# A change to a kernel

A Trainium2 kernel in raw Bass. Each change is traced through the code before it is run; then its result is given, and at the end why.

## The inputs

From the reference program:

~~~python
D_MODEL = 1024
BATCH = 1
SEQ = 256
DEPTH = 2
N_MEM = 256
N_A_LAYERS = DEPTH // 2
N_B_LAYERS = DEPTH - N_A_LAYERS
QBLOCK = 128
TOK_HEADS = 12
HEAD_DIM = 64
MEM_HEADS = 4
MEM_HEAD_DIM = 64
TOK_WIDTH = TOK_HEADS * HEAD_DIM
MEM_WIDTH = MEM_HEADS * MEM_HEAD_DIM
MIX_WIDTH = TOK_WIDTH + MEM_WIDTH
MLA_Q_RANK = 256
MLA_KV_RANK = 128
MLA_NOPE = 64
MLA_ROPE = 32
MLA_V = HEAD_DIM
ROPE_THETA = 10000.0
MLA_IN = MLA_Q_RANK + MLA_KV_RANK + MLA_ROPE + MEM_WIDTH
NSA_GROUPS = 2
NSA_HPG = TOK_HEADS // NSA_GROUPS
NSA_BRANCHES = 3
CMP_LEN = 32
CMP_STRIDE = 16
CMP_HIDDEN = 256
SEL_LEN = 64
SEL_TOPK = 16
WINDOW = 512
NSA_IN = TOK_WIDTH + TOK_HEADS * NSA_BRANCHES + MEM_WIDTH
NSA_KV = NSA_BRANCHES * 2 * NSA_GROUPS * HEAD_DIM
D_FF = 2816
DN_ALPHA = (2 * DEPTH) ** 0.25
DN_BETA = (8 * DEPTH) ** -0.25
LN_EPS = 1e-5
RMS_EPS = 1e-6
NEG = -1e30
FORCE_BONUS = 1e4
N_MIXERS = 2
N_A_LAYERS_2 = (DEPTH + N_MIXERS - 1) // N_MIXERS
N_B_LAYERS_2 = DEPTH // N_MIXERS
def setup_inputs(seed=0):
    out = dict(first_inputs(seed))
    for name, value in second_inputs(seed + 1).items():
        if name != "x":
            out[name + "_2"] = value
    return out
def setup_inputs(seed=0):
    import zlib
    import numpy as np
    out = dict(_drawn_inputs(seed))
    spreads = {}
    factors = {'mla_q_norm_g': 8.0,
     'mla_kv_norm_g': 8.0,
     'cmp_pos': 3.388,
     'cmp_b1': 8.0,
     'norm_g_2': 3.07,
     'hg_norm_g_2': 8.0,
     'lru_b_a_2': 50.492,
     'lru_b_x_2': 36.223,
     'final_g_2': 8.694,
     'lru_conv_b_2': 3.328}
    for name, (base, spread) in spreads.items():
        noise = np.random.default_rng([zlib.crc32(name.encode()), seed]).standard_normal(out[name].shape)
        drawn = base * np.exp(spread * noise) if base else spread * noise
        out[name] = __import__('jax').numpy.asarray(drawn.astype(out[name].dtype))
    for name, factor in factors.items():
        out[name] = (out[name] * factor).astype(out[name].dtype)
    return out
~~~

## The kernel

This version passes the check below. Parts that the changes do not touch are left out, as marked.

~~~python
import math
from contextlib import ExitStack
import numpy as np
import concourse.bass as bass
from concourse import mybir
F32 = mybir.dt.float32
U32 = mybir.dt.uint32
BF16 = mybir.dt.bfloat16
R32 = mybir.dt.float32r
ALU = mybir.AluOpType
ACT = mybir.ActivationFunctionType
AXIS = mybir.AxisListType
P = 128
T = 256
DM = 1024
KC = DM // P
TT = T // P
DEPTH = 2
D_FF = 2816
FT = D_FF // P
HEADS, HD = 12, 64
# ... lines 22 to 24 left out
CMP_LEN, CMP_STRIDE, CMP_HIDDEN = 32, 16, 256
N_CMP = (T - CMP_LEN) // CMP_STRIDE + 1
# ... lines 27 to 30 left out
PEER_HEADS, NKEYS, TOPK = 8, 128, 16
# ... lines 32 to 36 left out
PIECE = 2048
SLOTS = 6
HALF = PIECE // 2
LINE = 32
APART = 8
TILE_SLOTS = 6
Q_TILES = 2 * PEER_HEADS
U_TILES = Q_TILES
V_TILES = Q_TILES + NKEYS
LAYER_TILES = Q_TILES + 2 * NKEYS
N_TILES = DEPTH * LAYER_TILES
AHEAD = 3
# ... lines 49 to 56 left out
def piece_base(name):
    at = 0
    for part, n in STREAM:
        if part == name:
            return at
        at += n
    raise KeyError(name)
SPLIT = (("out0", 0, 4), ("out1", 0, 4), ("hg_out", 0, 4), ("lru_out", 1, 4))
def split_count(name, i, b):
    before = 0
    for part, first, end in SPLIT:
# ... lines 68 to 71 left out
PIECES_BEFORE = [piece_base("lru_in"), N_PIECES]
def columns(parts):
    at, where = 0, {}
# ... lines 75 to 86 left out
CMP_PITCH = 16
MEM_FILL = {1: (0, 6), 2: (6, 11), 3: (11, 16), 5: (16, 20), 6: (20, 24), 7: (24, 28), 8: (28, 32)}
GATE_PIECES = [0, 1, 2, 4]
LATE_PIECES = [3, 5, 6]
# ... lines 91 to 96 stand in the diff
LAYER_NORMS = 6
def turned(i):
    return i if i < LAYER_NORMS - 1 else i - 1
# ... lines 100 to 106 left out
class Chain:
# ... lines 108 to 113 left out
    def wait(self, n=None):
        self.engine.wait_ge(self.sem, self.n if n is None else n)
def build(nc, stream, tiles_in, keys_in, ada_in, c_in, xT_in, rows_in, tables_in, final_in, params_in, consts_in, attn_in,
          masks_in, out):
    ctx = ExitStack()
    with ctx:
# ... lines 120 to 122 left out
        def S(name):
            if name not in semaphores:
                semaphores[name] = ctx.enter_context(nc.semaphore(name))
            return semaphores[name]
        ring = sb("ring", [P, SLOTS, PIECE])
        ring_at = nc.sbuf_base - 4 * SLOTS * PIECE
        ring_low = nc.alloc_sbuf_tensor_at("ring_low", [P, SLOTS, PIECE], F32,
# ... lines 130 to 134 left out
        hT = sb("hT", [P, KC, T])
        out_rows = hT[:, :, :].rearrange("p (t c) w -> p t (c w)", t=TT)
        expert_src_low = nc.alloc_sbuf_tensor_at("expert_src_low", [P, KC, T], F32,
                                                 offset=nc.sbuf_base - 4 * KC * T)
        gated = sb("gated", [P, 4, T])
        hidden = sb("hidden", [P, 4, T])
        expert_src_high = nc.alloc_sbuf_tensor_at("expert_src_high", [P, KC, T], F32,
# ... lines 142 to 192 left out
        hid_high = parts.take(4, T)
# ... lines 194 to 200 left out
        tile_high = dense.take(AHEAD, HALF)
# ... lines 202 to 265 left out
        Y = [ctx.enter_context(nc.psum_tensor(f"gather{i}", [P, 512], F32)) for i in range(4)]
        B = [ctx.enter_context(nc.psum_tensor(f"turn{i}", [P, 512], F32)) for i in range(4)]
        piece_loaded = [S(f"piece_loaded{i}") for i in range(SLOTS)]
        piece_done = S("piece_done")
        tile_loaded = [S(f"tile_loaded{i}") for i in range(TILE_SLOTS)]
        tile_done = S("tile_done")
        def mm(out, lhsT, rhs, start, stop):
            return nc.tensor.matmul(out, lhsT, rhs, start=start, stop=stop, skip_group_check=True)
        def arrive(pe, q, turns=0):
            pe.wait_ge(piece_loaded[q % SLOTS], 16 * (q // SLOTS + 1) + 16 * turns)
        def slot(q, *shape):
            v = ring[:, q % SLOTS, :]
            if len(shape) == 2:
                return v[:, 0:shape[0] * shape[1]].rearrange("p (a b) -> p a b", b=shape[1])
            return v[:, 0:math.prod(shape)].rearrange("p (a b c) -> p a b c", b=shape[1], c=shape[2])
        def low_mm(bank, q, b, k, start, stop):
            wl = ring_low[:, q % SLOTS, b * HALF + k * P:b * HALF + (k + 1) * P].bitcast(R32)
            return mm(bank[:, 0:T], wl, src_high[:, k, :].bitcast(R32), start, stop)
        def pair_mm(bank, i, b, k, start, stop):
            wh = w_high[:, 2 * (i % 2) + b, k * P:(k + 1) * P].bitcast(R32)
# ... lines 286 to 291 left out
        def split_home(name, i, b):
            if name in ("out0", "out1"):
                words = out_first if i == 0 else out_rest[:, i - 1, :]
            elif name == "hg_out":
                return hg_high[2 * i + b][:, :]
            else:
# ... lines 298 to 309 stand in the diff
            end = PIECES_BEFORE[l]
            return end - 1 - (end - 1 - home) % SLOTS
        def tile_words(t, memory=ring):
            return memory[:, tile_home(t), t % 2 * HALF:(t % 2 + 1) * HALF]
        def tile_mm(out, t, k, high, low, start, stop):
            cols = slice(k * P, (k + 1) * P)
            wh = tile_high[:, t % AHEAD, cols].bitcast(R32)
            wl = tile_words(t, ring_low)[:, cols].bitcast(R32)
            xh, xl = high.bitcast(R32), low.bitcast(R32)
            mm(out, wh, xh, start, False)
            mm(out, wh, xl, False, False)
            return mm(out, wl, xh, False, stop)
        def project_pair(q, bank, src, ready=None):
            w = slot(q, 2, KC, P)
            for f in range(2):
                for k in range(KC):
                    if f == 0 and ready is not None:
                        ready(k)
                    last = mm(bank[:, f * T:(f + 1) * T], w[:, f, k, :], src[:, k, :], k == 0, k == KC - 1)
            return last
# ... lines 330 to 339 stand in the diff
            n = 4 * (e - LAYER_NORMS) + k % 4 + 1
            return (S("first_v"), n) if k < 4 else (S("first_s"), KC * LAYER_NORMS + n)
# ... lines 342 to 350 left out
        def _(sp):
            def load(q, s):
                sp.dma_start(ring[:, s, :], stream[q]).then_inc(piece_loaded[s], 16)
            sp.dma_start(hT[:, :, :], xT_in).then_inc(S("x_loaded"), 16)
# ... lines 355 to 360 left out
            with sp.Fori(1, rounds) as i:
                for s in range(SLOTS):
                    sp.wait_ge(piece_done, i * SLOTS + (s + 1 - SLOTS))
                    load(i * SLOTS + s, s)
            for q in range(rounds * SLOTS, PIECES_BEFORE[0]):
                sp.wait_ge(piece_done, q - SLOTS + 1)
                load(q, q % SLOTS)
            def load_tile(t, turns=0):
                sp.dma_start(tile_words(t), tiles_in[t + TILE_SLOTS * turns])\
                    .then_inc(tile_loaded[tile_slot(t)], 16)
            def experts(l):
                t0 = LAYER_TILES * l
                end = PIECES_BEFORE[l]
# ... lines 374 to 492 left out
        pr.at = BEFORE * T
# ... lines 494 to 508 left out
        def _(pe):
# ... lines 510 to 534 stand in the diff
                    last = nc.tensor.transpose(B[k // 4][:, k % 4 * P:(k % 4 + 1) * P],
                                               mod[:, at + k:at + k + 1].to_broadcast([P, P]), identity)
                last.then_inc(S("gates_spread"), 1)
            def ffn(m):
                q0 = piece_base(f"ffn{m}")
                t0 = FT * m
                w0 = part_base(m)
                def half(i, b, turns):
                    pe.wait_ge(S("low_ready"), w0 + 2 * i + b + 1 + 12 * turns)
                def up(i, n, turns=0):
                    for f in range(2):
                        half(i, f, turns)
                        if n >= 2:
                            pe.wait_ge(S("halves_summed"), 2 * (t0 + n - 2) + f + 1 + 8 * turns)
                        for k in range(KC):
                            last = split_mm(B[2 * (n % 2) + f], q0 + i, i, f, k)
                        last.then_inc(*((S("half_used"), 1) if f == 0 else (piece_done, 1)))
                def up_first():
                    def rest(f, k, first):
                        return low_mm(B[f], q0, f, k, first and k == 0, not first and k == KC - 1)
                    def both(f, k, first):
                        return pair_mm(B[f], 0, f, k, first and k == 0, not first and k == KC - 1)
                    if m == 0:
                        pe.wait_ge(S("source_ready"), KC)
                        for f in range(2):
                            pe.wait_ge(S("high_ready"), w0 + f + 1)
                            for k in range(KC):
                                both(f, k, True)
                        for f in range(2):
                            half(0, f, 0)
                            for k in range(KC):
# ... lines 566 to 583 stand in the diff
                    wl = ring_low[:, (q0 + i) % SLOTS, j * HALF:(j + 1) * HALF][:, cols].bitcast(R32)
                    hid = (hid_high if high else hid_low)[:, (n + j) % 4, tt * P:(tt + 1) * P].bitcast(R32)
                    out = Y[2 * tt + b][:, :]
                    last = mm(out, hid, wh, first, False)
                    return mm(out, hid, wl, False, False) if high else last
                def down(i, n, tile, turns=0, first=False):
                    for j in range(2):
# ... lines 591 to 596 left out
                        last.then_inc(*((S("half_used"), 1) if j == 0 else (piece_done, 1)))
# ... lines 598 to 643 left out
                def ready(k):
                    pe.wait_ge(S("mix_low"), PAIRS * m + k + 1)
# ... lines 646 to 668 left out
            def attend(m):
# ... lines 670 to 690 left out
                for n in range(len(us) + 4):
# ... lines 692 to 725 left out
                    if n >= 4:
# ... lines 727 to 733 left out
                        for r, half in enumerate(u["halves"]):
                            first = u["kind"] == "mla" or (r == 0 and u["tt"] != 1)
# ... lines 736 to 742 left out
            def ready_for(m, kind):
# ... lines 744 to 746 left out
                    return [("mem_ready", 2 * (m + 1))]
# ... lines 748 to 756 stand in the diff
                mm(B[3][:, T:2 * T], mean_mat, c_sq[:, 2, :], True, True).then_inc(S("latent_sums"), 1)
                mem_kv(0, 0, 4 * KC)
                q0 = piece_base("mla_up")
# ... lines 760 to 762 left out
                for i in range(6):
                    bank = B[i % 4]
# ... lines 765 to 787 left out
                for i in range(4):
# ... lines 789 to 791 left out
                              True, True)
# ... lines 793 to 801 stand in the diff
                    arrive(pe, q0 + i)
                    w = slot(q0 + i, 8, T)
# ... lines 804 to 838 left out
                                  w[:, 2, k * HD:(k + 1) * HD], k == 0, k == 1)
# ... lines 840 to 853 stand in the diff
                        for s in range(TT):
                            last = nc.tensor.transpose(Y[0][:, s * 64:s * 64 + HEADS * 3], gates_wide[:, s * P:(s + 1) * P],
# ... lines 856 to 861 stand in the diff
                    h = 2 * i + b
                    wh = hin_high[h % 4][:, k * P:(k + 1) * P].bitcast(R32)
# ... lines 864 to 870 stand in the diff
                    last.then_inc(*((S("half_used"), 1) if b == 0 else (piece_done, 1)))
# ... lines 872 to 881 stand in the diff
                    for b in range(2):
                        pe.wait_ge(S("low_ready"), part_base(4) + 2 * i + b + 1)
                        for k in range(KC):
                            last = product(i, b, k)
# ... lines 886 to 941 left out
            def out_by_source(name, src, src_low, ready, bank_free=None, native=0, tail=3):
# ... lines 943 to 948 left out
                def product(k, n):
                    out, tok, cols = Y[n][:, :], slice(n // 2 * P, (n // 2 + 1) * P), slice(n % 2 * 512, (n % 2 + 1) * 512)
                    if k < native:
                        return mm(out, src[:, k, tok], slot(q0 + k // 2, 2, DM)[:, k % 2, cols], k == 0, k == KC - 1)
                    xh, xl = expert_src_high[:, k, tok].bitcast(R32), src_low[:, k, tok].bitcast(R32)
                    wh = split_home(name, k // 2, k % 2)[:, cols].bitcast(R32)
                    wl = split_half(name, k // 2, k % 2, ring_low)[:, cols].bitcast(R32)
                    mm(out, xh, wh, k == 0, False)
                    mm(out, xh, wl, False, False)
                    return mm(out, xl, wh, False, k == KC - 1)
# ... lines 959 to 967 left out
                for n in range(4):
                    for k in range(KC - tail, KC):
# ... lines 970 to 972 left out
                        last = product(k, n)
                        if n == 3 and k % 2 == 1:
                            last.then_inc(piece_done, 1)
                    if n < 3:
# ... lines 977 to 987 stand in the diff
                    w = slot(q0 + GATE_PIECES[i], 8, 2, P)
                    for f in range(8):
                        n = 4 * i + f // 2
                        bank = B[n % 4]
# ... lines 992 to 1001 left out
                def late(j):
                    q = q0 + LATE_PIECES[j]
                    arrive(pe, q)
                    project_pair(q, Y[j], hT).then_inc(piece_done, 1)
# ... lines 1006 to 1015 left out
                keep_going(B[2], 14)
# ... lines 1017 to 1022 stand in the diff
                e0 = NKEYS * l
                g0 = N_GROUPS * l
                def scores(h):
# ... lines 1026 to 1030 left out
                    for j in range(4):
                        tt, hp = j // 2, 2 * h + j % 2
                        last = mm(Y[h % 4][:, j * P:(j + 1) * P], peer_qT[:, hp, tt * P:(tt + 1) * P],
# ... lines 1034 to 1053 stand in the diff
                    project(u0 + n, B[n % 3][:, 0:T], turns)
                def gates(j, turns=0):
# ... lines 1056 to 1062 left out
                def down_mm(n, tt, b, high, first=False):
                    t = v0 + n
                    cols = slice(b * HALF // 2, (b + 1) * HALF // 2)
                    vh = tile_high[:, t % AHEAD, cols].bitcast(R32)
                    vl = tile_words(t, ring_low)[:, cols].bitcast(R32)
                    hid = (expert_high if high else expert_low)[:, n % 4, tt * P:(tt + 1) * P].bitcast(R32)
                    out = Y[2 * tt + b][:, :]
# ... lines 1070 to 1076 stand in the diff
                    for tt in range(TT):
                        for b in range(2):
                            down_mm(n, tt, b, True, first)
                            last = down_mm(n, tt, b, False)
                    last.then_inc(tile_done, 1)
                def down_last():
# ... lines 1083 to 1093 left out
                    for b in range(2):
                        for n in range(NKEYS - 3, NKEYS):
                            last = passes(n, 1, b)
                            if b == 1:
                                last.then_inc(tile_done, 1)
# ... lines 1099 to 1141 left out
                down_last()
            pe.wait_ge(S("x_loaded"), 16)
# ... lines 1144 to 1172 stand in the diff
            def run(out, in_, func, **kw):
                return nc.scalar.activation(out, in_, func, **kw)
            def evacuate(i, tt, columns):
                for k in columns:
                    act.wait_ge(S("rows_turned"), turn_count(turned(i), tt, k))
                    run(hT[:, k, tt * P:(tt + 1) * P], turn_home(tt, k), ACT.Identity,
                        bias=offset_of(i, k), scale=gain_of(i, k)).then_inc(S(("first_s", "input_s")[tt]), 1)
# ... lines 1180 to 1236 left out
            def source_high(norm, src_high=src_high):
                def chunk(k):
                    if norm is not None:
                        e = turned(norm)
                        act.wait_ge(*first_tile(e, k))
                        act.wait_ge(S(("input_v", "input_s")[k // 4]), KC // 2 * e + k % 4 + 1)
                    run(src_high[:, k, :].bitcast(R32), hT[:, k, :], ACT.Copy).then_inc(S("source_high"), 1)
                return chunk
# ... lines 1245 to 1251 stand in the diff
                run(hin_high[h % 4][:, :].bitcast(R32), ring[:, q % SLOTS, b * HALF:(b + 1) * HALF], ACT.Copy)\
                    .then_inc(S("high_ready"), 1)
            def take_gate_rows(r):
                act.wait_ge(S("gates_spread"), r + 1)
# ... lines 1256 to 1271 stand in the diff
                    .then_inc(S("split_high"), 1)
# ... lines 1273 to 1288 stand in the diff
                        weight_high(q0 + i + 2, i, 1, turns)
                if m < ADA_STAGES:
                    act.wait_ge(S("c_loaded"), 16 * (m + 1))
                    run(c_row, c_row, ACT.Silu).then_inc(S("c_ready"), 1)
# ... lines 1293 to 1306 left out
            def mem_keys(m):
                act.wait_ge(piece_done, piece_base(f"mem{m}") + 1)
                run(k_mem[:, :, :], Y[1][:, :], ACT.Copy).then_inc(S("mem_ready"), 1)
            def mem_values(m):
                act.wait_ge(piece_done, piece_base(f"mem{m}") + 3)
                run(v_mem[:, :, :], Y[2][:, :], ACT.Copy).then_inc(S("mem_ready"), 1)
# ... lines 1313 to 1585 left out
            def peer(l):
                t0 = LAYER_TILES * l
                u0, v0 = t0 + U_TILES, t0 + V_TILES
                e0 = NKEYS * l
                g0 = N_GROUPS * l
                def high(t, turns=0):
                    act.wait_ge(tile_loaded[tile_slot(t)], 16 * tile_turn(t) + 32 * turns)
                    run(tile_high[:, t % AHEAD, :].bitcast(R32), tile_words(t), ACT.Copy)\
                        .then_inc(S("tile_high"), 1)
                def done(t, turns=0):
                    act.wait_ge(tile_done, t + 1 + 12 * turns)
# ... lines 1597 to 1626 left out
                def down(n, turns=0):
                    if n + AHEAD >= NKEYS:
                        return
                    done(v0 + n, turns)
                    if n + AHEAD < NKEYS:
                        high(v0 + n + AHEAD, turns)
# ... lines 1633 to 1640 stand in the diff
                for h in range(8):
                    for f in range(2):
                        t = t0 + 2 * h + f
                        done(t)
# ... lines 1645 to 1654 left out
                for n in range(48, BEFORE):
# ... lines 1656 to 1659 left out
                    if n == BEFORE - 3:
                        for j in range(3):
                            act.wait_ge(S("choices_turned"), 3 * l + j + 1)
                            run(keyed[:, j, :], Y[j][:, 0:T], ACT.Copy).then_inc(S("keyed_ready"), 1)
# ... lines 1664 to 1691 left out
            attend(1)
# ... lines 1693 to 1700 stand in the diff
            rms_norm(8)
# ... lines 1702 to 1705 left out
        def _(dve):
# ... lines 1707 to 1710 left out
            def evacuate_first(i, k):
                dve.wait_ge(S("rows_turned"), turn_count(turned(i), 0, k))
                V.tensor_scalar(hT[:, k, 0:P], turn_home(0, k), gain_of(i, k), offset_of(i, k), ALU.mult, ALU.add)\
                    .then_inc(S("first_v"), 1)
            def evacuate(i, after=None):
                for k in range(4):
                    dve.wait_ge(S("rows_turned"), turn_count(turned(i), 1, k))
                    V.tensor_scalar(hT[:, k, P:T], turn_home(1, k), gain_of(i, k), offset_of(i, k), ALU.mult, ALU.add)\
                        .then_inc(S("input_v"), 1)
                    if after is not None and k >= 1:
                        after(k - 1)
                if after is not None:
                    for k in range(3, KC):
                        after(k)
            def split_low(name, i, b):
                dve.wait_ge(S("split_high"), split_count(name, i, b))
                V.tensor_tensor(split_half(name, i, b, ring_low).bitcast(R32), split_half(name, i, b, ring),
                                split_home(name, i, b), ALU.subtract).then_inc(S("split_low"), 1)
            def half(b):
                return slice(b * DM // 2, (b + 1) * DM // 2)
            def layer_stat(i, tt, b, ready):
                dve.wait_ge(*ready[2 * tt + b])
# ... lines 1733 to 1745 left out
            def layer_norm(i, ready, after=None):
                for tt in range(TT):
# ... lines 1748 to 1751 left out
                    for b in range(2):
                        V.tensor_scalar(n_rows[:, tt, half(b)], n_rows[:, tt, half(b)], moments[:, tt, 0:1],
                                        inverse[:, tt:tt + 1], ALU.subtract, ALU.mult).then_inc(S("normed"), 1)
# ... lines 1755 to 1839 left out
            def output(tt, b):
                V.scalar_tensor_tensor(out_rows[:, tt, half(b)], x_rows[:, tt, half(b)], rms_inverse[:, tt:tt + 1],
# ... lines 1842 to 1847 stand in the diff
                return chunk
            def hin_rest(h):
                i, b = divmod(h, 2)
                s, cols = (piece_base("hg_in") + i) % SLOTS, slice(b * HALF, (b + 1) * HALF)
                dve.wait_ge(S("high_ready"), part_base(4) + h + 1)
                V.tensor_tensor(ring_low[:, s, cols].bitcast(R32), ring[:, s, cols], hin_high[h % 4][:, :],
                                ALU.subtract).then_inc(S("low_ready"), 1)
            def weight_low(stage, q, i, b, turns=0, loop=6):
                cols = slice(b * HALF, (b + 1) * HALF)
                dve.wait_ge(S("high_ready"), part_base(stage) + 2 * i + b + 1 + 2 * loop * turns)
                V.tensor_tensor(ring_low[:, q % SLOTS, cols].bitcast(R32), ring[:, q % SLOTS, cols],
# ... lines 1859 to 1865 stand in the diff
                V.tensor_copy(hid_high[:, n4, :].bitcast(R32), hidden[:, n4, :]).then_inc(S(high), 1)
                dve.wait_ge(S(high), n + 1)
                V.tensor_tensor(hid_low[:, n4, :].bitcast(R32), hidden[:, n4, :], hid_high[:, n4, :],
                                ALU.subtract).then_inc(S(ready), 1)
            def ffn(m):
# ... lines 1871 to 1876 left out
                def step(i, n, turns=0):
                    if m < ADA_STAGES:
                        ada_sum(i, turns)
                    if i + 2 < FFN_PIECES:
                        weight_low(m, q0 + i + 2, i + 2, 0, turns)
# ... lines 1882 to 1893 stand in the diff
                                               gated[:, n % 4, :], ALU.mult, ALU.mult)\
                            .then_inc(S("hidden_full"), 1)
                        hidden_parts(n % 4, tile, "hidden_full", "hidden_high", "hidden_ready")
                    if i + 2 < FFN_PIECES:
# ... lines 1898 to 1907 left out
            def mla():
# ... lines 1909 to 1931 left out
                for i in range(6):
                    bank = B[i % 4][:, :].rearrange("p (a t) -> p a t", t=T)
# ... lines 1934 to 2217 left out
            def lru():
# ... lines 2219 to 2280 left out
                for k in range(2, KC):
                    split_low("lru_out", k // 2, k % 2)
                    dve.wait_ge(S("out_high"), KC + k - 1)
                    V.tensor_tensor(lru_low[:, k, :].bitcast(R32), lru_out[:, k, :], expert_src_high[:, k, :],
                                    ALU.subtract).then_inc(S("out_low"), 1)
            class Lows:
# ... lines 2287 to 2293 stand in the diff
                    while self.t < t:
                        self.low(self.t)
                        self.t += 1
                def share(self, n):
                    self.owed += n
                    self.until(self.t + int(self.owed))
                    self.owed -= int(self.owed)
            def top16(rows, spare, top, index, n, lows):
# ... lines 2302 to 2310 left out
                each(lambda r: V.max_index(index(r)[:, 8:16], top(r)[:, 8:16], spare(r)))
            def peer(l):
                t0 = LAYER_TILES * l
# ... lines 2314 to 2320 stand in the diff
                lows.until(t0 + 6)
                for h in range(8):
# ... lines 2323 to 2459 left out
            nsa()
            attend(1)
# ... lines 2462 to 2469 stand in the diff
            rms_norm(8, 1, expert_ends(0))
            lru()
# ... lines 2472 to 2474 left out
        def _(pool):
# ... lines 2476 to 2481 left out
            def update_step(i, s):
                tt = s // 2
                if s == 0:
                    pool.wait_ge(S("table_loaded"), 16 * (i + 1))
                    pool.wait_ge(*((S("input_v"), 4 * (i + 1)) if i not in (1, 4) else
# ... lines 2487 to 2497 left out
            def update_rows(i):
                for s in range(4):
# ... lines 2500 to 2506 stand in the diff
                load(m, 0, 0)
# ... lines 2508 to 2510 left out
                done = 0
                if m == 1:
# ... lines 2513 to 2517 left out
                    done = 8
# ... lines 2519 to 2543 left out
    half = ROPE // 2
# ... lines 2545 to 2548 left out
        at = ATTN[name]
# ... lines 2550 to 2569 left out
    rows, cols = w.shape
# ... lines 2571 to 2590 left out
        gate, up = tiles(w_gu[:, :D_FF]), tiles(w_gu[:, D_FF:])
# ... lines 2592 to 2688 left out
~~~

## The check

Each version is built for the chip and then run in the instruction-level simulator with its race detector on. The run must end, and the outputs must be finite and agree with the reference within bounds. A version can fail by a data race, a semaphore race, a deadlock, NaN or inf, wrong values, a read of memory that it has not written, or a refusal by the build. The simulator fills memory that was never written with NaN and refuses most reads of bytes that still belong to an earlier tile.

## Change 1, to the kernel above

~~~diff
--- before.py
+++ after.py
@@ -91,6 +91,7 @@
 HG_LEVELS = [64, 32, 16, 8, 4, 2, 1, 0]
 N_MASKS = len(HG_LEVELS) * P
 FFN_PIECES = 33
+WHOLE = (1, 3, 4)
 ADA_TILES = 12 * KC
 ADA_STAGES = 3
 ADA_PER_STAGE = ADA_TILES // ADA_STAGES
@@ -298,12 +299,14 @@
                 words = lru_high[i - 1]
             return words[:, b * HALF:(b + 1) * HALF]
         def part_base(stage):
-            return 2 * FFN_PIECES * stage
+            return 2 * FFN_PIECES * stage - sum(s <= stage for s in WHOLE)
         def tile_slot(t):
             return t % LAYER_TILES % TILE_SLOTS
         def tile_turn(t):
             s = tile_slot(t)
             return t // LAYER_TILES * len(range(s, LAYER_TILES, TILE_SLOTS)) + t % LAYER_TILES // TILE_SLOTS + 1
+        def split_tile(t):
+            return t - t // LAYER_TILES
         def tile_home(t):
             return (tile_slot(t) // 2 + t // LAYER_TILES) % (TILE_SLOTS // 2)
         def last_piece(l, home):
@@ -330,10 +333,12 @@
         def turn_home(tt, k):
             bank = B[3] if tt == 1 and k < 2 else Y[2 * tt + k // 4]
             return bank[:, k % 4 * P:(k % 4 + 1) * P]
-        FILLERS = [(0, 11), (0, 8), (0, 8), (0, 8), (0, 8), (31, 3), (6, 11), (5, 11), (3, 11)]
+        FILLERS = [(0, 0), (0, 0), (0, 0), (0, 0), (0, 0), (31, 0), (6, 0), (5, 0), (3, 0)]
         TURN_ENDS = [(0, 3), (0, 7), (1, 1), (1, 3), (1, 7)]
+        def turn_base(e):
+            return len(TURN_ENDS) * e + (e > 6)
         def turn_count(e, tt, k):
-            return len(TURN_ENDS) * e + 1 + [end >= (tt, k) for end in TURN_ENDS].index(True)
+            return turn_base(e) + 1 + [end >= (tt, k) for end in TURN_ENDS].index(True)
         def first_tile(e, k):
             if e < LAYER_NORMS:
                 return S("first_s"), KC * e + k + 1
@@ -510,25 +515,45 @@
             def keep_going(bank, products, left=identity, right=identity):
                 for _ in range(products):
                     mm(bank[:, 0:P], left, right, True, True)
-            def turn_rows(e):
+            def turn_rows(e, first, at=5):
                 before = FILLERS[e]
                 for tt in range(TT):
-                    if e == 2:
-                        keep_going(B[2], before[tt], hid_high[:, 0, 0:P].bitcast(R32), hid_high[:, 1, 0:P].bitcast(R32))
-                    else:
-                        keep_going(B[2], before[tt])
+                    keep_going(B[2], before[tt])
+                    if tt == 1:
+                        for k in range(at):
+                            first(0, k)
                     for k in range(KC):
                         if k % 4 == 0:
                             pe.wait_ge(S("normed"), 4 * e + 2 * tt + k // 4 + 1)
                         last = nc.tensor.transpose(turn_home(tt, k), n_rows[:, tt, k * P:(k + 1) * P], identity)
                         if (tt, k) in TURN_ENDS:
                             last.then_inc(S("rows_turned"), 1)
-            def normed(i):
+                for k in range(at, KC):
+                    first(0, k)
+                for k in range(KC):
+                    first(1, k)
+            def by_tile(i, bank, weights, done):
                 e = turned(i)
-                def ready(k):
-                    pe.wait_ge(*first_tile(e, k))
-                    pe.wait_ge(S(("input_v", "input_s")[k // 4]), KC // 2 * e + k % 4 + 1)
-                return ready
+                def first(tt, k):
+                    if tt == 0:
+                        pe.wait_ge(*first_tile(e, k))
+                    else:
+                        pe.wait_ge(S(("input_v", "input_s")[k // 4]), KC // 2 * e + k % 4 + 1)
+                    for f, words in enumerate(weights):
+                        last = mm(bank[:, f * T + tt * P:f * T + (tt + 1) * P], words(k), hT[:, k, tt * P:(tt + 1) * P],
+                                  k == 0 and f == 0 and tt == 0, k == KC - 1)
+                    if (tt, k) == (1, KC - 1) and done is not None:
+                        last.then_inc(done, 1)
+                    elif (tt, k) == (1, KC // 2 - 1) and done is tile_done:
+                        last.then_inc(S("rows_turned"), 1)
+                return first
+            def pair_by_tile(i, q, bank):
+                arrive(pe, q)
+                w = slot(q, 2, KC, P)
+                return by_tile(i, bank, [lambda k, f=f: w[:, f, k, :] for f in range(2)], piece_done)
+            def half_by_tile(i, q):
+                arrive(pe, q)
+                return by_tile(i, B[0], [lambda k: ring[:, q % SLOTS, k * P:(k + 1) * P]], S("half_used"))
             def spread_gates(r):
                 at = 48 * (r // 2) + 24 * (r % 2) + 16
                 for k in range(KC):
@@ -566,18 +591,28 @@
                                 last = rest(f, k, False)
                             last.then_inc(*((S("half_used"), 1) if f == 0 else (piece_done, 1)))
                         return
-                    for f in range(2):
-                        half(0, f, 0)
+                    if m not in WHOLE:
+                        for f in range(2):
+                            half(0, f, 0)
+                        for k in range(KC):
+                            pe.wait_ge(S("source_high"), KC * m + k + 1)
+                            for f in range(2):
+                                rest(f, k, True)
+                        for k in range(KC):
+                            pe.wait_ge(S("source_ready"), KC * m + k + 1)
+                            for f in range(2):
+                                last = both(f, k, False)
+                                if k == KC - 1:
+                                    last.then_inc(*((S("half_used"), 1) if f == 0 else (piece_done, 1)))
+                        return
+                    half(0, 1, 0)
                     for k in range(KC):
                         pe.wait_ge(S("source_high"), KC * m + k + 1)
-                        for f in range(2):
-                            rest(f, k, True)
+                        rest(1, k, True)
                     for k in range(KC):
                         pe.wait_ge(S("source_ready"), KC * m + k + 1)
-                        for f in range(2):
-                            last = both(f, k, False)
-                            if k == KC - 1:
-                                last.then_inc(*((S("half_used"), 1) if f == 0 else (piece_done, 1)))
+                        last = both(1, k, False)
+                    last.then_inc(piece_done, 1)
                 def down_mm(i, n, j, tt, b, high, first=False):
                     cols = slice(b * HALF // 2, (b + 1) * HALF // 2)
                     wh = w_high[:, 2 * (i % 2) + j, cols].bitcast(R32)
@@ -748,9 +783,9 @@
                 return [("nsa_q_ready", 4), ("gates_ready", 1), ("shared_s", 4), ("shared_v", 8)]
             def mla_projections():
                 q0 = piece_base("mla_in")
-                for i in range(3):
+                for i in range(1, 3):
                     arrive(pe, q0 + i)
-                    project_pair(q0 + i, B[i], hT, normed(0) if i == 0 else None).then_inc(piece_done, 1)
+                    project_pair(q0 + i, B[i], hT).then_inc(piece_done, 1)
                 pe.wait_ge(S("latent_squares"), 1)
                 for k in range(2):
                     mm(B[3][:, 0:T], mean_mat, c_sq[:, k, :], k == 0, k == 1)
@@ -793,9 +828,8 @@
                     last.then_inc(heads_filled(n)[0], 1)
             def shared_keys():
                 q0 = piece_base("nsa_kv")
-                for i in range(2):
-                    arrive(pe, q0 + i)
-                    project_pair(q0 + i, B[i], hT, normed(2) if i == 0 else None).then_inc(piece_done, 1)
+                arrive(pe, q0 + 1)
+                project_pair(q0 + 1, B[1], hT).then_inc(piece_done, 1)
                 q0 = piece_base("cmp")
                 def hidden_rows(i):
                     j = i // 2
@@ -840,14 +874,12 @@
                 last.then_inc(piece_done, 1)
             def nsa_projections():
                 q0 = piece_base("nsa_in")
-                ready = normed(3)
                 arrive(pe, q0)
                 w = slot(q0, KC, HEADS * 3)
                 for k in range(KC):
-                    ready(k)
                     last = mm(B[2][0:HEADS * 3, 0:T], w[:, k, :], hT[:, k, :], k == 0, k == KC - 1)
-                last.then_inc(piece_done, 1)
-                for i in range(4):
+                last.then_inc(piece_done, 2)
+                for i in range(1, 4):
                     arrive(pe, q0 + 1 + i)
                     if i == 1:
                         pe.wait_ge(S("gates_copied"), 1)
@@ -856,6 +888,11 @@
                                                        identity[0:HEADS * 3, 0:HEADS * 3])
                         last.then_inc(S("gates_turned"), 1)
                     project_pair(q0 + 1 + i, B[i], hT).then_inc(piece_done, 1)
+            def nsa_first():
+                q = piece_base("nsa_in") + 1
+                arrive(pe, q)
+                w = slot(q, 2, KC, P)
+                return by_tile(3, B[0], [lambda k, f=f: w[:, f, k, :] for f in range(2)], None)
             def hgrn():
                 q0 = piece_base("hg_in")
                 def product(i, b, k):
@@ -864,7 +901,7 @@
                     wl = ring_low[:, (q0 + i) % SLOTS, b * HALF + k * P:b * HALF + (k + 1) * P].bitcast(R32)
                     xh, xl = expert_src_high[:, k, :].bitcast(R32), hin_low[:, k, :].bitcast(R32)
                     out = B[i % 4][:, b * T:(b + 1) * T]
-                    mm(out, wh, xh, k == 0 and (i > 0 or b == 0), False)
+                    mm(out, wh, xh, k == 0 and i > 0, False)
                     mm(out, wh, xl, False, False)
                     return mm(out, wl, xh, False, k == KC - 1)
                 def done(last, b):
@@ -872,10 +909,8 @@
                 pe.wait_ge(S("low_ready"), part_base(4) + 2)
                 for k in range(KC):
                     pe.wait_ge(S("source_ready"), KC * 4 + k + 1)
-                    for b in range(2):
-                        last = product(0, b, k)
-                        if k == KC - 1:
-                            done(last, b)
+                    last = product(0, 1, k)
+                done(last, 1)
                 for i in range(1, 12):
                     if i >= 4:
                         pe.wait_ge(S("hg_taken"), i - 3)
@@ -977,11 +1012,11 @@
                         last.then_inc(S("out_summed"), 1)
             def lru():
                 q0 = piece_base("lru_in")
-                for i in range(5):
+                for i in range(1, 5):
                     arrive(pe, q0 + i)
                     if i >= 4:
                         pe.wait_ge(S("lru_taken"), i - 3)
-                    project_pair(q0 + i, B[i % 4], hT, normed(8) if i == 0 else None).then_inc(piece_done, 1)
+                    project_pair(q0 + i, B[i % 4], hT).then_inc(piece_done, 1)
                 q0 = piece_base("lru_gates")
                 def gates(i):
                     arrive(pe, q0 + GATE_PIECES[i])
@@ -1017,6 +1052,10 @@
                 out_by_source("lru_out", lru_out, lru_low,
                               lambda k: pe.wait_ge(*((S("lru_mixed"), 1) if k < 2 else (S("out_low"), KC + k - 1))),
                               native=2)
+            def tile_by_tile(i, t):
+                pe.wait_ge(tile_loaded[tile_slot(t)], 16 * tile_turn(t))
+                words = tile_words(t)
+                return by_tile(i, B[0], [lambda k: words[:, k * P:(k + 1) * P]], tile_done)
             def peer(l):
                 t0 = LAYER_TILES * l
                 u0, v0 = t0 + U_TILES, t0 + V_TILES
@@ -1034,20 +1073,26 @@
                                   peer_keys[:, hp, :], True, True)
                     last.then_inc(S("peer_s_filled"), 1)
                 def project(t, out, turns=0):
-                    pe.wait_ge(S("tile_low"), t + 1 + 12 * turns)
+                    pe.wait_ge(S("tile_low"), split_tile(t) + 12 * turns)
                     for k in range(KC):
                         last = tile_mm(out, t, k, expert_src_high[:, k, :], expert_src_low[:, k, :],
                                        k == 0, k == KC - 1)
                     last.then_inc(tile_done, 1)
                 def project_first():
-                    pe.wait_ge(S("tile_low"), t0 + 2)
+                    tile = t0 + 1
+                    cols = [slice(k * P, (k + 1) * P) for k in range(KC)]
+                    wh, wl = tile_high[:, tile % AHEAD, :].bitcast(R32), tile_words(tile, ring_low).bitcast(R32)
+                    out = B[0][:, T:2 * T]
+                    pe.wait_ge(S("tile_low"), split_tile(t0 + 1))
+                    for k in range(KC):
+                        pe.wait_ge(S("source_high"), KC * (5 + l) + k + 1)
+                        xh = expert_src_high[:, k, :].bitcast(R32)
+                        mm(out, wh[:, cols[k]], xh, False, False)
+                        mm(out, wl[:, cols[k]], xh, False, False)
                     for k in range(KC):
                         pe.wait_ge(S("source_ready"), KC * (5 + l) + k + 1)
-                        for f in range(2):
-                            last = tile_mm(B[0][:, f * T:(f + 1) * T], t0 + f, k, expert_src_high[:, k, :],
-                                           expert_src_low[:, k, :], k == 0 and f == 0, k == KC - 1)
-                            if k == KC - 1:
-                                last.then_inc(tile_done, 1)
+                        last = mm(out, wh[:, cols[k]], expert_src_low[:, k, :].bitcast(R32), False, k == KC - 1)
+                    last.then_inc(tile_done, 1)
                 def up(n, turns=0):
                     if n >= 3:
                         pe.wait_ge(S("expert_gelu"), e0 + n - 2 + 12 * turns)
@@ -1070,7 +1115,7 @@
                     last = mm(out, hid, vh, first, False)
                     return mm(out, hid, vl, False, False) if high else last
                 def down_ready(n, turns=0):
-                    pe.wait_ge(S("tile_low"), v0 + n + 1 + 12 * turns)
+                    pe.wait_ge(S("tile_low"), split_tile(v0 + n) + 12 * turns)
                     pe.wait_ge(S("expert_hidden"), e0 + n + 1 + 12 * turns)
                 def down(n, turns=0, first=False):
                     down_ready(n, turns)
@@ -1144,29 +1189,29 @@
             keep_going(Y[3], 7, hT[:, 0, 0:P], hT[:, 0, 0:P])
             ffn(0)
             pe.wait_ge(S("loaded"), 16 * 4)
-            turn_rows(turned(0))
+            turn_rows(turned(0), pair_by_tile(0, piece_base("mla_in"), B[0]))
             mla_projections()
             attend(0)
             mixer_out(0)
-            turn_rows(turned(1))
+            turn_rows(turned(1), half_by_tile(1, piece_base("ffn1")))
             ffn(1)
-            turn_rows(turned(2))
+            turn_rows(turned(2), pair_by_tile(2, piece_base("nsa_kv"), B[0]))
             shared_keys()
             ffn(2)
-            turn_rows(turned(3))
+            turn_rows(turned(3), nsa_first())
             nsa_projections()
             pe.wait_ge(S("nsa_q_ready"), 4)
             attend(1)
             mixer_out(1)
-            turn_rows(turned(4))
+            turn_rows(turned(4), half_by_tile(4, piece_base("ffn3")))
             ffn(3)
-            turn_rows(turned(6))
+            turn_rows(turned(6), half_by_tile(6, piece_base("hg_in")), 3)
             hgrn()
-            turn_rows(turned(7))
+            turn_rows(turned(7), tile_by_tile(7, 0))
             peer(0)
-            turn_rows(turned(8))
+            turn_rows(turned(8), pair_by_tile(8, piece_base("lru_in"), B[0]))
             lru()
-            turn_rows(turned(9))
+            turn_rows(turned(9), tile_by_tile(9, LAYER_TILES))
             peer(1)
         @block.scalar
         def _(act):
@@ -1245,7 +1290,7 @@
             def hin_half(h):
                 i, b = divmod(h, 2)
                 q = piece_base("hg_in") + i
-                if b == 0:
+                if b == 0 or h == 1:
                     arrive(act, q)
                 if h >= 4:
                     act.wait_ge(*hin_used(h - 4))
@@ -1256,16 +1301,16 @@
                 for b in range(2):
                     run(gate_rows[:, b * DM // 2:(b + 1) * DM // 2], B[b][:, :], ACT.Copy)\
                         .then_inc(S("gate_rows_ready"), 1)
-            def weight_high(q, i, b, turns=0):
-                if b == 0:
+            def weight_high(q, i, b, turns=0, first=False):
+                if b == 0 or first:
                     arrive(act, q, turns)
                 run(w_high[:, 2 * (i % 2) + b, :].bitcast(R32), ring[:, q % SLOTS, b * HALF:(b + 1) * HALF],
                     ACT.Copy).then_inc(S("high_ready"), 1)
             def first_weights(m):
                 q0 = piece_base(f"ffn{m}")
                 for i in range(2):
-                    for b in range(2):
-                        weight_high(q0 + i, i, b)
+                    for b in range(i == 0 and m in WHOLE, 2):
+                        weight_high(q0 + i, i, b, first=i == 0)
             def split_high(name, i, b):
                 arrive(act, piece_base(name) + i)
                 run(split_home(name, i, b).bitcast(R32), split_half(name, i, b, ring), ACT.Copy)\
@@ -1273,16 +1318,20 @@
             def ffn(m):
                 q0 = piece_base(f"ffn{m}")
                 def step(i, n, turns=0):
+                    whole = m in WHOLE and i == 0
                     gate, up = (None, None) if n is None else (B[2 * (n % 2)], B[2 * (n % 2) + 1])
                     if i + 2 < FFN_PIECES:
                         act.wait_ge(S("half_used"), FFN_PIECES * m + i + 1 + 6 * turns)
-                        if n is not None:
+                        if whole:
+                            run(gated[:, 0, :], gate[:, 0:T], ACT.Silu).then_inc(S("gate_ready"), 1)
+                        elif n is not None:
                             run(gated[:, n % 4, :], gate[:, T:2 * T], ACT.Copy).then_inc(S("rest_copied"), 1)
                         weight_high(q0 + i + 2, i, 0, turns)
                     if i < 31:
                         act.wait_ge(piece_done, q0 + i + 1 + 6 * turns)
                     if n is not None:
-                        run(hidden[:, n % 4, :], up[:, T:2 * T], ACT.Copy).then_inc(S("rest_copied"), 1)
+                        run(hidden[:, n % 4, :], up[:, T:2 * T], ACT.Copy).then_inc(S("rest_copied"), 2 if whole else 1)
+                    if n is not None and not whole:
                         act.wait_ge(S("halves_summed"), 2 * (FT * m + n) + 1 + 8 * turns)
                         run(gated[:, n % 4, :], gated[:, n % 4, :], ACT.Silu).then_inc(S("gate_ready"), 1)
                     if i + 2 < FFN_PIECES:
@@ -1633,8 +1682,7 @@
                     if n + 4 < NKEYS:
                         hidden_high(n + 4, turns)
                 act.wait_ge(piece_done, max(last_piece(l, (TILE_SLOTS + t % AHEAD) // 2) for t in (t0, t0 + 1)) + 1)
-                for t in range(t0, t0 + 2):
-                    high(t)
+                high(t0 + 1)
                 rms_norm(7 + 2 * l, source_high(7 + 2 * l, expert_src_high))
                 act.wait_ge(piece_done, PIECES_BEFORE[l])
                 high(t0 + 2)
@@ -1693,8 +1741,7 @@
             first_weights(3)
             layer_norm(4, source_high(4))
             ffn(3)
-            for h in range(2):
-                hin_half(h)
+            hin_half(1)
             layer_and_rms_norm()
             hgrn()
             peer(0)
@@ -1842,6 +1889,10 @@
                                        final_row[:, half(b)], ALU.mult, ALU.mult).then_inc(S("output_ready"), 1)
             def source_low(stage, src_high=src_high, src_low=src_low):
                 def chunk(k):
+                    if stage >= 5 and k == 0:
+                        dve.wait_ge(S("rows_turned"), turn_base(6 + 2 * (stage - 5)) + len(TURN_ENDS) + 1)
+                    if stage >= 5 and k == KC // 2:
+                        dve.wait_ge(tile_done, LAYER_TILES * (stage - 5) + 1)
                     dve.wait_ge(S("source_high"), KC * stage + k + 1)
                     V.tensor_tensor(src_low[:, k, :].bitcast(R32), hT[:, k, :], src_high[:, k, :],
                                     ALU.subtract).then_inc(S("source_ready"), 1)
@@ -1859,7 +1910,7 @@
                                 w_high[:, 2 * (i % 2) + b, :], ALU.subtract).then_inc(S("low_ready"), 1)
             def first_weights(m):
                 for i in range(2):
-                    for b in range(2):
+                    for b in range(i == 0 and m in WHOLE, 2):
                         weight_low(m, piece_base(f"ffn{m}") + i, i, b)
             def hidden_parts(n4, n, full, high, ready):
                 dve.wait_ge(S(full), n + 1)
@@ -1882,12 +1933,14 @@
                     if n is not None:
                         tile = FT * m + n + 4 * turns
                         gate, up = B[2 * (n % 2)], B[2 * (n % 2) + 1]
-                        dve.wait_ge(S("rest_copied"), 2 * tile + 1)
-                        V.tensor_tensor(gated[:, n % 4, :], gate[:, 0:T], gated[:, n % 4, :], ALU.add)\
-                            .then_inc(S("halves_summed"), 1)
+                        whole = m in WHOLE and i == 0
+                        if not whole:
+                            dve.wait_ge(S("rest_copied"), 2 * tile + 1)
+                            V.tensor_tensor(gated[:, n % 4, :], gate[:, 0:T], gated[:, n % 4, :], ALU.add)\
+                                .then_inc(S("halves_summed"), 1)
                         dve.wait_ge(S("rest_copied"), 2 * tile + 2)
                         V.tensor_tensor(hidden[:, n % 4, :], up[:, 0:T], hidden[:, n % 4, :], ALU.add)\
-                            .then_inc(S("halves_summed"), 1)
+                            .then_inc(S("halves_summed"), 2 if whole else 1)
                         dve.wait_ge(S("halves_summed"), 2 * tile + 2)
                         dve.wait_ge(S("gate_ready"), tile + 1)
                         V.scalar_tensor_tensor(hidden[:, n % 4, :], hidden[:, n % 4, :], 0.5,
@@ -2287,7 +2340,7 @@
                 def __init__(self, t):
                     self.t, self.owed = t, 0.0
                 def low(self, t, turns=0):
-                    dve.wait_ge(S("tile_high"), t + 1 + 12 * turns)
+                    dve.wait_ge(S("tile_high"), split_tile(t) + 12 * turns)
                     V.tensor_tensor(tile_words(t, ring_low).bitcast(R32), tile_words(t), tile_high[:, t % AHEAD, :],
                                     ALU.subtract).then_inc(S("tile_low"), 1)
                 def until(self, t):
@@ -2314,7 +2367,7 @@
                 u0, v0 = t0 + U_TILES, t0 + V_TILES
                 e0 = NKEYS * l
                 g0 = N_GROUPS * l
-                lows = Lows(t0)
+                lows = Lows(t0 + 1)
                 lows.until(t0 + 2)
                 name, r = (("hg_out", 0), ("lru_out", 2))[l]
                 rms_norm(7 + 2 * l, r, out_ends(name, 2 + l), source_low(5 + l, expert_src_high, expert_src_low))
@@ -2462,8 +2515,7 @@
             first_weights(3)
             layer_norm(4, out_ends("out1", 1), source_low(3))
             ffn(3)
-            for h in range(2):
-                hin_rest(h)
+            hin_rest(1)
             layer_and_rms_norm(ends(3))
             hgrn()
             peer(0)
@@ -2500,7 +2552,7 @@
                     update_step(i, s)
             for m in range(ADA_STAGES):
                 if m > 0:
-                    pool.wait_ge(S("high_ready"), part_base(m) + 1)
+                    pool.wait_ge(S("high_ready"), part_base(m) + (2 if m in WHOLE else 1))
                 else:
                     pool.wait_ge(S("x_loaded"), 16)
                 pool.dma_start(c_row, c_in).then_inc(S("c_loaded"), 16)
~~~

### Trace

1. Inventory, in diff order.
 - `WHOLE`, `part_base`, `split_tile`: counts of `high_ready`/`low_ready` and `tile_high`/`tile_low`.
 - `FILLERS`, `turn_base`: filler products and `rows_turned` counts.
 - `turn_rows`, `by_tile`, `pair_by_tile`, `half_by_tile`: products of `hT` into `B[0]`, interleaved with transposes into `Y` and `B[3]`.
 - `up_first`: half 0 removed for stages 1 and 3.
 - MLA, shared keys, NSA, HGRN, LRU: first product moved into `turn_rows`.
 - `tile_by_tile`, `project_first`: tile t0 in native words, tile t0+1 in `B[0]` columns 256..511.
 - Scalar: `hin_half`, `weight_high`, FFN `whole`, peer `high(t0 + 1)`.
 - Vector: new waits in `source_low`, first weights, FFN sums, `Lows`, `hin_rest`.
 - Pool: a `high_ready` threshold.

2. Do the split counts agree? Stage 0 gives 66 increments. Stage 1 starts at half (0,1), the 67th; `part_base(1)` = 65, plus 2, is 67. It ends at 131 = `part_base(2)`. Stage 2 ends at 197; stage 3 starts at 196+2 = 198 and ends at 262. HGRN half 1 wants 261+2 = 263. Pool waits for 67 at stage 1 and 132 at stage 2, each the first increment of its stage. These close.

3. Tile counts: the first split tile is 1, and `split_tile(1)` = 1. With L = 272, layer 0 gives 271 increments; tile 273 is increment 272, and `split_tile(273)` = 272. `Lows(t0 + 1)` and `high(t0 + 1)` both skip t0. Closed.

4. PSUM bits in `B[0]`: only (tt,k,f) = (0,0,0) has start. By the Trainium skill's PSUM page, this clears the bank's bits on the written quadrants, so the other columns overwrite once and then add. Intervening transposes go to `Y` and `B[3]`, and fillers are zero products. HGRN `product(0, 1, k)` and `project_first` write columns 256..511 without start after that clear, so they overwrite first. In `up_first`, `B[1]` gets its own start at `rest(1, 0, True)`. Closed.

5. Does the FFN's whole half let `B[0]` be rewritten early? Scalar reads `gate[:, 0:T]` with Silu, then copies up and adds 2 to `rest_copied`. Vector waits for `2 * tile + 2` and adds 2 to `halves_summed`. `up(2)` waits for 2*t0+1 before writing `B[0]`. The Silu precedes the copy on ScalarE, whose queue is strict FIFO by the skill's PSUM page; detailed completion handling in the detector is not printed. Both increment totals stay two per tile. The Silu output is covered by `gate_ready`. No count fault appears; the loop ranges are left out.

6. Other moved products: `pair_by_tile` adds one `piece_done`, replacing the dropped i = 0 trip. NSA has `done` None and later adds 2 for pieces q0 and q0+1, after both products in PE order. `half_by_tile` adds `half_used` once, replacing the first half. The totals agree.

7. `rows_turned`: each norm has five increments; `tile_by_tile` adds a sixth at (1,3) because `KC // 2 - 1` = 3. For norm 7, e = 6 and `turn_base(6)` = 30, so the transposes end at 35 and the extra gives 36. `turn_base(7)` = 36, `turn_base(8)` = 41, and the second extra gives 47. The Vector thresholds are 30+5+1 = 36 and 41+5+1 = 47. The numbers match.

8. Why is this wait needed? `expert_src_low` is placed at `nc.sbuf_base - 4 * KC * T` just after `hT`, so it is `hT`. `source_low(5 + l, ...)` overwrites each chunk in place. PE now reads `hT` natively, so the overwrite must follow those reads. Value 36 comes after every tt = 0 product and tt = 1 products 0..3; `tile_done` ≥ 1 covers 4..7. Memory safety closes if the waits can be met.

9. Can 36 be reached? PE in `first(1, 3)` waits on `S("input_v")` for `KC // 2 * e + k % 4 + 1` = 24+3+1 = 28. Those increments come from Vector's `evacuate`:
 - k=0: waits for its transpose, writes `hT[:, 0, P:T]`, `input_v` = 25, no `after`.
 - k=1: writes, `input_v` = 26, then `if after is not None and k >= 1: after(k - 1)` calls `after(0)`.
 - `after(0)` is `chunk(0)` of stage 5: `if stage >= 5 and k == 0` waits for `rows_turned` ≥ 36.
 - k=2 and k=3, giving 27 and 28, stand behind that wait on the same instruction stream.

10. PE's side: transposes bring `rows_turned` to 35, then `first(0, 5..7)`, `first(1, 0)` on 25, `first(1, 1)` on 26, and `first(1, 2)` needs 27. It never arrives. The 36 is attached to `first(1, 3)`, behind it. Vector waits for PE and PE waits for Vector.

11. Can another increment supply 36? `rows_turned` is incremented only in `turn_rows` and `by_tile`, both on PE; the next norm's turns follow `peer(0)`. Can Scalar supply `input_v`? Its `evacuate` increments `first_s` or `input_s`. So neither side is rescued by a printed line.

12. Is `evacuate` used with this `after`? Vector's `rms_norm` body is left out. The printed call passes `source_low(5 + l, ...)` as its last argument, and the printed `evacuate` is the `input_v` producer, with `evacuate_first` as its partner for `first_v`, which `first_tile` uses only for e ≥ 6. If `rms_norm` hands `after` to `evacuate`, the cycle is certain; if it evacuates all four chunks first, the wait can be met. The diff does not touch either.

13. Is anything earlier blocked likewise? For stages 1, 3 and 4, `source_low` has no new wait. `chunk(0)` waits only for `source_high`, and Scalar's chunk 0 needs `input_v` for k = 0, already given. PE's `first(0, k)` before the tt = 1 transposes needs only tt = 0 evacuations. Those norms proceed.

14. The tile load is not circular: `tile_by_tile(7, 0)` waits for tile 0, whose ring home is freed by pieces PE finished in HGRN. `project_first` on `source_high` and `source_ready` merely stands behind the cycle.

15. Weighing: counts, bank bits and in-place protection agree. The dominant risk is the order on Vector in `peer(0)`: the whole-prefix wait for 36 sits in a callback that the printed `evacuate` makes after two of four chunks. The expected failure is a hang at the first expert norm, with the unseen `rms_norm` body as the remaining doubt.

Verdict before the run: it deadlocks (chance of passing: 27 in 100).

### Result

The version deadlocked.

~~~text
DeadlockException: Deadlock detected!
simulate(): machine quiescent with 31 timeline(s) still parked — deadlock:
  Core 0: PE waits for DVE, DVE waits for PE.
  The program has branches, so an instruction said to be still to come may never run.
  Core 0: PE is stuck at I-6113 (Matmult, kernel.py:274): input_v (Sem130) is 26 and must be >= 27. DVE I-17295 (TensorScalarPtr, kernel.py:1765) would add 1, but comes 2 instructions after I-17292, where DVE is stuck; 9 more instructions would add to it.
  Core 0: DVE is stuck at I-17292 (EventSemaphore, ju
~~~

## Trying a fix

Steps 8 to 12 found it: PE's message, `input_v` at 26 against 27, is `first(1, 2)`; DVE's `EventSemaphore` is likely `chunk(0)`'s wait for 36. The four evacuations must precede every callback, in layer 1's expert norm too. Moving them keeps the wait that guards `hT`.

~~~diff
--- before.py
+++ after.py
@@ -1765,8 +1765,6 @@
                     V.tensor_scalar(hT[:, k, P:T], turn_home(1, k), gain_of(i, k), offset_of(i, k), ALU.mult, ALU.add)\
                         .then_inc(S("input_v"), 1)
-                    if after is not None and k >= 1:
-                        after(k - 1)
                 if after is not None:
-                    for k in range(3, KC):
+                    for k in range(KC):
                         after(k)
             def split_low(name, i, b):
~~~

`input_v` reaches 28 without any callback, so PE can issue `first(1, 3)` and raise `rows_turned` to 36; then `chunk(0)` proceeds. Chunk 4's `tile_done` wait needs only Scalar's `input_s` increments. The other norms keep their counts and data, and no printed evacuation depends on a callback. The risk is a fault in the expert stage or the LRU layer that the hang hid, in left-out lines. Chance of passing: 85 in 100.

The patched version passed the check.

The patched version's pass confirms that the cycle is gone and no second fault showed; it was not run on a chip. The patch cures the hang and keeps the wait. "must precede every callback" holds only for the two expert norms: `chunk(0)` has the wait, and chunks 1 to 3, which overwrite `hT` with no `rows_turned` wait of their own, must stay behind it. Where other norms pass a callback to `evacuate`, likely among them 1 and 4 through the left-out `layer_norm`, the overlap of callbacks with evacuations is given up needlessly.

## Why change 1 failed

Each engine runs its own stream in order and meets the others only through semaphores, as the Trainium skill's architecture page states. Before the change `chunk(0)` waited only for `source_high`, which Scalar could give after evacuations already made, and PE did not read `hT` natively in `peer`. The wait is needed now, since `expert_src_low` lies on `hT`. A chip would hang on the same two waits (not run).

The trace in hindsight. The cause was reached properly: steps 9 and 10 decided it. Step 4 is false at "fillers are zero products": `FILLERS` keeps 31, 6, 5 and 3 products before tt = 0 for e = 5 to 8; only the tt = 1 counts are all zero. They write `B[2]`, so the finding on `B[0]` stands.

Step 12's doubt about the unseen `rms_norm` body is settled by the runs: moving the callbacks within `evacuate` removed the hang, so the callback did run there. Step 14's claim that the ring home is freed by pieces finished in HGRN rested on left-out lines. Step 5's loop ranges were also unseen. The trace named no second fault, and the patched version showed none.

To carry over. When a callback gains a wait on another engine, find where in the caller's loop it runs, and check that the awaited increment does not depend on anything that the caller issues later, such as later trips of that same loop.
